# A change to a kernel

A Trainium2 kernel in Tile. Each change is traced through the code before it is run; then its result is given, and at the end why.

## The inputs

From the reference program:

~~~python
D_MODEL = 1024
BATCH = 1
SEQ = 1024
DEPTH = 2
GRID_W = 64
CTX_LEN = 256
HEAD_DIM = 64
ATT_Q_HEADS = 8
ATT_KV_HEADS = 2
ATT_GROUP = ATT_Q_HEADS // ATT_KV_HEADS
ATT_WIDTH = ATT_Q_HEADS * HEAD_DIM
KV_WIDTH = ATT_KV_HEADS * HEAD_DIM
WINDOW = 128
BLOCK = 128
ROPE_BASE = 10000.0
ROPE_PAIRS = HEAD_DIM // 4
CONV_WIDTH = 512
CONV_TAPS = 31
DN_HEADS = 4
DN_HEAD_DIM = 128
DN_WIDTH = DN_HEADS * DN_HEAD_DIM
SHORT_TAPS = 3
CHUNK = 64
BRANCH_WIDTH = 512
N_BRANCH = 3
DEEPNORM_ALPHA = (2 * DEPTH) ** 0.25
DEEPNORM_BETA = (8 * DEPTH) ** -0.25
LN_EPS = 1e-5
RMS_EPS = 1e-6
NEG_INF = -1e30
COL_NAMES = ('a_q', 'a_k', 'a_v', 'a_z', 'b_glu', 'b_z', 'c_qkv', 'c_z', 'c_a', 'c_b', 'gate')
COL_SIZES = (ATT_WIDTH, KV_WIDTH, KV_WIDTH, ATT_WIDTH, 2 * CONV_WIDTH, CONV_WIDTH,
             3 * DN_WIDTH, DN_WIDTH, 2 * DN_HEADS, 2 * DN_HEADS, N_BRANCH * D_MODEL)
IN_WIDTH = sum(COL_SIZES)
kernel_name = 'hybrid_diffusion_trunk'
~~~

The reference program's inputs, by name, type and shape:

~~~text
x: float32 [1, 1024, 1024]
c: float32 [1, 1024]
ctx: float32 [1, 256, 1024]
c_ctx: float32 [1024]
w_ada: float32 [2, 1024, 3072]
b_ada: float32 [2, 3072]
w_in: float32 [2, 1024, 7952]
a_sink: float32 [2, 8]
b_conv_w: float32 [2, 31, 512]
b_conv_b: float32 [2, 512]
b_norm_g: float32 [2, 512]
b_norm_b: float32 [2, 512]
c_conv_w: float32 [2, 3, 1536]
c_a_log: float32 [2, 2, 4]
c_dt_bias: float32 [2, 2, 4]
c_norm_g: float32 [2, 128]
w_branch: float32 [2, 3, 512, 1024]
w_out: float32 [2, 1024, 1024]
ln_g: float32 [2, 1024]
ln_b: float32 [2, 1024]
~~~

## The kernel

This version passes the check below. Parts that the changes do not touch are left out, as marked.

~~~python
from collections import deque
from contextlib import ExitStack
import numpy as np
import concourse.bass as bass
import concourse.tile as tile
from concourse import mybir
F32 = mybir.dt.float32
F32R = mybir.dt.float32r
I32 = mybir.dt.int32
AF = mybir.ActivationFunctionType
ALU = mybir.AluOpType
AX = mybir.AxisListType
PSUM = bass.MemoryType.PSUM
DRAM = bass.MemoryType.DRAM
P = 128
D = 1024
KD = 8
LCTX = 256
SEQ = 1024
T = LCTX + SEQ
NT = T // P
DEPTH = 2
TAPS = 31
# ... lines 24 to 53 left out
    starts += [off["gate"] + i * P for i in range(24)]
    starts += [off["a_k"], off["a_v"]]
    return starts, off["c_a"]
C_ID = 0
C_ONE = 128
C_BAND = 256
# ... lines 60 to 68 stand in the diff
V_NG = 40
V_NB = 44
V_CB = 48
V_CG = 52
V_C3 = 53
V_C31 = 89
V_N = 213
def constants():
    c = np.zeros((P, C_N), np.float32)
    i = np.arange(P)
    c[:, C_ID:C_ID + P] = np.eye(P)
    c[:, C_ONE:C_ONE + P] = 1.0
    kp = np.arange(384) - P
    c[:, C_BAND:C_BAND + 384] = np.where(np.abs(kp[None, :] - i[:, None]) <= P, 0.0, NEG)
    for d in range(2):
        ok = (i[:, None] <= i[None, :]) if d == 0 else (i[:, None] >= i[None, :])
# ... lines 85 to 94 stand in the diff
    ang = (pos[:, None, :] * inv[None, :, None].astype(np.float32)).astype(np.float32)
    cs, sn = np.cos(ang).astype(np.float32), np.sin(ang).astype(np.float32)
    cs4 = np.stack([cs, cs], 1).reshape(64, SEQ)
    sn4 = np.stack([-sn, sn], 1).reshape(64, SEQ)
    rope = np.stack([np.tile(cs4, (2, 1)), np.tile(sn4, (2, 1))], 1)
    return c, np.ascontiguousarray(rope.astype(np.float32))
STAGES = ['first', 'invert', 'conv', 'attention', 'ada_start', 'ada_scale', 'ada_gate']
class Trunk:
    def __init__(self, ctx, tc, I, out, dbg=None):
        self.ctx, self.tc, self.nc, self.I, self.out = ctx, tc, tc.nc, I, out
# ... lines 105 to 107 left out
        self.cst = ent(tc.tile_pool(name="cst", bufs=1))
        self.res = ent(tc.tile_pool(name="res", bufs=1))
        self.wp = ent(tc.tile_pool(name="wp", bufs=2))
        self.tp = ent(tc.tile_pool(name="tp", bufs=2))
        self.pp = ent(tc.tile_pool(name="pp", bufs=1, space=PSUM))
        self.dr = ent(tc.tile_pool(name="dr", bufs=1, space=DRAM))
        c = self.cst.tile([P, C_N], F32, name="consts")
        nc.sync.dma_start(c, I["consts"])
        self.ident = c[:, C_ID:C_ID + P]
        self.ones = c[:, C_ONE:C_ONE + P]
        self.band = c[:, C_BAND:C_BAND + 384]
# ... lines 119 to 126 stand in the diff
        nc.vector.tensor_scalar(self.om, self.ones, 1.0 / D, None, ALU.mult)
        self.pe = 0.0
        self.main = deque()
        self.active = []
        self.done = set()
# ... lines 132 to 134 left out
    def spawn(self, name, gen, wait=0.0):
        self.active.append([self.pe + wait, name, gen])
# ... lines 137 to 156 left out
    def until(self, *names):
        while not all(n in self.done for n in names):
            self.tick()
# ... lines 160 to 163 left out
    def mm(self, out, lhsT, rhs, start=True, stop=True):
        n, m = rhs.free_size(), lhsT.free_size()
        if rhs.dtype == F32R:
            c = n * (1 if n >= 256 else 4)
        else:
# ... lines 169 to 178 stand in the diff
        return self.pp.tile([P, 512], F32, tag="sd", name="sd", bufs=5)
    def phase(self, name):
        return self.tc.tile_pool(name=name, bufs=1, reuse_waits="tile")
    def rsqrt(self, y, x, t, iters=3):
        nc = self.nc
        nc.vector.tensor_scalar(t.bitcast(I32), x.bitcast(I32), 1, None, ALU.arith_shift_right)
        nc.vector.tensor_scalar(y.bitcast(I32), t.bitcast(I32), -1, 0x5F3759DF, ALU.mult, ALU.add)
        for _ in range(iters):
# ... lines 187 to 189 left out
    def load_w(self, src, k, n=P, dve=0):
        nc = self.nc
        hi, lo = [], []
        for a in range(0, k, 4):
# ... lines 194 to 197 left out
            nc.scalar.activation(h, raw, AF.Copy)
# ... lines 199 to 204 left out
    def mm3(self, out, hi, lo, rhi, rlo, k):
        n = 3 * k
        i = 0
        for kk in range(k):
            for a, b in ((hi, rhi), (hi, rlo), (lo, rhi)):
                self.mm(out, a(kk), b(kk), start=(i == 0), stop=(i == n - 1))
# ... lines 211 to 216 left out
        for c0, n in chunks:
# ... lines 218 to 220 left out
    def ada_start(self, l):
        nc, I = self.nc, self.I
        if l == 0:
# ... lines 224 to 227 left out
            nc.scalar.activation(th, cc, AF.Tanh, scale=0.5)
            nc.vector.scalar_tensor_tensor(th, th, 1.0, cc, ALU.add, ALU.mult)
            nc.vector.tensor_scalar(self.sc, th, 0.5, None, ALU.mult)
            self.rs = self.cst.tile([P, 512], F32, name="rs")
            nc.gpsimd.memset(self.rs, 0.0)
            self.nrs = 0
        A = {}
        A["vec"] = self.cst.tile([P, V_N], F32, name=f"vec{l}")
        nc.sync.dma_start(A["vec"], I["vecs"][l])
        A["a"] = self.cst.tile([P, 24, 2], F32, name=f"ada{l}")
        for n in ("s1", "us", "ub", "ga"):
            A[n] = self.cst.tile([P, KD, 2], F32, name=f"{n}_{l}")
        return A
    def ada_cols(self, l, A, j0, nj, wk):
        nc = self.nc
        w = nj * P
        rows = self.sdps()
        for s in range(2):
            for q in range(4):
                self.mm(rows[32 * q:32 * q + 2, :w], self.sc[:, 2 * q + s, :], wk(2 * q + s),
                        start=(s == 0), stop=(s == 1))
        o = (self.nrs * w) % 512
        self.nrs += 1
        rs = self.rs[:, o:o + w]
        for q in range(4):
            nc.scalar.activation(rs[32 * q:32 * q + 2, :], rows[32 * q:32 * q + 2, :w], AF.Copy)
# ... lines 254 to 262 stand in the diff
        a, q = A["a"], slice(k0, k1)
        nc.vector.tensor_scalar(A["s1"][:, q], a[:, 8 + k0:8 + k1, :], 1.0, None, ALU.add)
        if l == 0:
            nc.vector.tensor_copy(A["us"][:, q], A["s1"][:, q])
            nc.vector.tensor_copy(A["ub"][:, q], a[:, q, :])
            return
        bc = lambda v: self.vec[:, v + k0:v + k1].unsqueeze(2).to_broadcast([P, k1 - k0, 2])
        nc.vector.tensor_tensor(A["us"][:, q], A["s1"][:, q], bc(V_LNG), ALU.mult)
        nc.vector.tensor_tensor(A["ub"][:, q], A["s1"][:, q], bc(V_LNB), ALU.mult)
        nc.vector.tensor_tensor(A["ub"][:, q], A["ub"][:, q], a[:, q, :], ALU.add)
    def ada_item(self, l, A, j):
        w = self.aw.tile([P, KD, P], F32, tag="aw", name="aw")
        self.nc.sync.dma_start(w, self.I["w_ada"][l, j // 4, :, :, (j % 4) * P:(j % 4 + 1) * P])
        self.spawn(f"adac{l}_{j}", self.ada_cols(l, A, j, 1, lambda k: w[:, k, :]), 7000.0)
        yield
    def ada_gate(self, A):
        self.nc.vector.tensor_scalar(A["ga"], A["a"][:, 16:24, :], INV_ALPHA, None, ALU.mult)
    def first(self):
        nc, I = self.nc, self.I
        A = self.ada_start(0)
        self.vec = A["vec"]
        with self.phase("ada0") as ph:
            for i in range(2):
                for n in (i, i + 2):
                    w = ph.tile([P, KD, 512], F32, tag="wada", name="wada", bufs=4)
                    nc.sync.dma_start(w, I["w_ada"][0, n])
                    for _ in self.ada_cols(0, A, 4 * n, 4, lambda k: w[:, k, :]):
                        pass
                self.ada_scale(0, A, 4 * i, 4 * i + 4)
        with self.phase("fu") as ph:
            for c0, n in FULL:
                for k in range(KD):
                    x = ph.tile([P, 512], F32, tag="x", name="x", bufs=6)
                    nc.sync.dma_start(x[:, :n], I["xT"][:, k, c0:c0 + n])
                    self.write_u(ph, x[:, :n], k, c0, n, A, nc.gpsimd if k % 3 == 2 else nc.vector)
        return A
    def write_u(self, ph, x, k, c0, n, A, eng):
        nc = self.nc
        v = 1 if c0 < LCTX else 0
        s, b = A["us"][:, k, v:v + 1], A["ub"][:, k, v:v + 1]
        hi, lo = self.uhi[:, k, c0:c0 + n], self.ulo[:, k, c0:c0 + n]
        u = ph.tile([P, 512], F32, tag="u32", name="u32", bufs=2)
        nc.scalar.activation(hi, x, AF.Identity, bias=b, scale=s)
        nc.vector.tensor_scalar(u[:, :n], x, s, b, ALU.mult, ALU.add)
        eng.tensor_tensor(lo, u[:, :n], hi.bitcast(F32), ALU.subtract)
    def kv(self, l, S, ready):
# ... lines 309 to 312 left out
        def back(c0, n, r):
            ps = self.sdps()
            for i in range(n // P):
                self.tr(ps[:, i * P:(i + 1) * P], r[:, i * P:(i + 1) * P])
            s = self.tp.tile([P, 512], F32, tag="th", name="vs", bufs=3)
            nc.scalar.activation(s[:, :n], ps[:, :n], AF.Copy)
            nc.sync.dma_start(S["V"][:, c0 // P:(c0 + n) // P, :], s[:, :n].rearrange("p (t c) -> p t c", c=P))
        for grp in ((CH_C, CH_A), (CH_B,)):
            for which in range(2):
                for c0, n in grp:
# ... lines 323 to 326 left out
                    for _ in self.mm3(ps[:, :n], (kh, vh)[which], (kl, vl)[which], *self.urhs(c0, n), KD):
# ... lines 328 to 331 left out
                    if which == 0:
                        self.rope(ps, c0, n, lambda r, c0, n: nc.sync.dma_start(S["K"][:, c0:c0 + n], r))
                    else:
                        r = self.tp.tile([P, 512], F32, tag="th", name="vr", bufs=3)
                        nc.scalar.activation(r[:, :n], ps[:, :n], AF.Copy)
                        pend.append((c0, n, r))
        aw = []
        for a in range(0, KD, 4):
# ... lines 340 to 342 left out
            nc.scalar.activation(w[:, :, :16], raw, AF.Copy)
            nc.gpsimd.tensor_tensor(w[:, :, 16:], raw, w[:, :, :16].bitcast(F32), ALU.subtract)
            aw.append(w)
        self.ab = self.tp.tile([P, NT, 16], F32, tag="ab", name="ab", bufs=1)
        apend = []
# ... lines 348 to 356 stand in the diff
            for k in range(KD):
                for j, u in enumerate((rh, rl)):
                    self.mm(ps[:32, :n], aw[k // 4][:, k % 4, :], u(k), start=(k == j == 0), stop=(k == KD - 1 and j == 1))
                if k == 4 and pend:
                    back(*pend.pop(0))
# ... lines 362 to 364 left out
            r = self.tp.tile([P, 512], F32, tag="th", name="ar", bufs=3)[:32]
            nc.scalar.activation(r[:, :n], ps[:32, :n], AF.Copy)
            apend.append((c0, n, r))
        self.spawn(f"decay{l}", self.decay(l, S, aback, apend), 2000.0)
    def rope(self, ps, c0, n, sink):
        nc = self.nc
        r0 = self.tp.tile([P, 512], F32, tag="th", name="r0", bufs=3)
        nc.scalar.activation(r0[:, :n], ps[:, :n], AF.Copy)
        if c0 >= LCTX:
            r1 = self.tp.tile([P, 512], F32, tag="r1", name="r1", bufs=1)
            tb = self.tp.tile([P, 2, 512], F32, tag="rtab", name="rtab", bufs=1)
# ... lines 376 to 381 left out
    def decay(self, l, S, aback, apend):
        nc, I = self.nc, self.I
# ... lines 384 to 386 left out
        ab = self.ab
        C = {}
        W = NT * 8
        def col(name, n=8):
            C[name] = self.cst.tile([P, NT, n], F32, tag=name, name=name)
            return C[name]
        def tmp(name):
            return self.cst.tile([P, NT, 8], F32, tag=name, name=name)
        sm = self.cst.tile([P, 2, 8], F32, tag="sm", name="sm")
        nc.sync.dma_start(sm, I["dec"][l].unsqueeze(0).to_broadcast([P, 2, 8]))
# ... lines 397 to 399 left out
        nc.vector.tensor_tensor(t, ab[:, :, 0:8], sm[:, 1, :].unsqueeze(1).to_broadcast([P, NT, 8]), ALU.add)
        nc.scalar.activation(e, t, AF.Abs)
        nc.scalar.activation(e, e, AF.Exp, scale=-1.0)
# ... lines 403 to 414 left out
        nc.vector.tensor_tensor(t, t, na.unsqueeze(1).to_broadcast([P, NT, 8]), ALU.mult)
        nc.vector.tensor_scalar(g, t, -1.0, -120.0, ALU.mult, ALU.max)
        be = col("beta")
        nc.scalar.activation(e, ab[:, :, 8:16], AF.Exp, scale=-1.0)
# ... lines 419 to 421 left out
        ps = self.sdps()
        gv = ps[:, 0:W].rearrange("p (t c) -> p t c", c=8)
        gl = ps[:, W:2 * W]
        for d in range(2):
            self.mm(gv[:, :, 4 * d:4 * d + 4], self.cum[d], g[:, :, 4 * d:4 * d + 4])
        self.mm(gl, self.ones, g.rearrange("p t c -> p (t c)"))
# ... lines 428 to 437 left out
        pt = self.sdps()
        self.tr(pt[:W, :P], fl(gc))
# ... lines 440 to 443 left out
        col("rq", 4)
        self.C = C
    def cgran(self, l, ph, H, which, h):
        nc = self.nc
        while which == 0 and h >= 2 and f"d1{l}_{h - 2}" not in self.done:
# ... lines 449 to 455 stand in the diff
        def sink(ps, c0, n):
            o = 1 + c0 if c0 < LCTX else 2 + c0
            nc.scalar.activation(pre[:, o:o + n], ps[:, :n], AF.Copy)
        yield from self.proj(l, g, chunks, sink)
        a, b = (0, 1281) if full else (257, 1281)
        hh = ph.tile([P, 1281], F32, tag="ch", name="ch", bufs=2)
        w = lambda j: self.vec[:, V_C3 + g * 3 + j:V_C3 + g * 3 + j + 1]
        nc.scalar.activation(hh[:, a:b], pre[:, a:b], AF.Copy, scale=w(0))
        nc.vector.scalar_tensor_tensor(hh[:, a:b], pre[:, a + 1:b + 1], w(1), hh[:, a:b], ALU.mult, ALU.add)
        nc.vector.scalar_tensor_tensor(hh[:, a:b], pre[:, a + 2:b + 2], w(2), hh[:, a:b], ALU.mult, ALU.add)
        th = ph.tile([P, 1281], F32, tag="cth", name="cth", bufs=1)
        nc.scalar.activation(th[:, a:b], hh[:, a:b], AF.Tanh, scale=0.5)
        if which == 2:
            nc.vector.scalar_tensor_tensor(hh, th, 1.0, hh, ALU.add, ALU.mult)
            H["v"] = hh
# ... lines 471 to 476 stand in the diff
                continue
            n = (tb - ta) * P
            nc.vector.scalar_tensor_tensor(
                KQ[:, ta:tb, which, :], th[:, o:o + n].rearrange("p (t j) -> p t j", j=P), 1.0,
                hh[:, o:o + n].rearrange("p (t j) -> p t j", j=P), ALU.add, ALU.mult)
# ... lines 482 to 504 stand in the diff
            nc.vector.memset(x, 1.0)
            nc.vector.tensor_scalar(x[:, 0, :], sv[:, 0, :], 4.0 * RMS_EPS, None, ALU.add)
            nc.vector.tensor_scalar(x[:, 1, 2:], sv[:, 1, 2:], 4.0 * RMS_EPS, None, ALU.add)
        self.rsqrt(y, x, tt)
        nc.vector.tensor_scalar(C["rq"][:, :, h], y[:, 1, :], P ** -0.5, None, ALU.mult)
        nc.vector.tensor_tensor(tt[:, 0, :], y[:, 0, :], y[:, 0, :], ALU.mult)
        for d in range(2):
            nc.vector.tensor_tensor(C["betap"][:, :, 4 * d + h], C["beta"][:, :, 4 * d + h], tt[:, 0, :], ALU.mult)
        nc.vector.scalar_tensor_tensor(x[:, 0, :], x[:, 0, :], 0.5, y[:, 0, :], ALU.mult, ALU.mult)
        for ta, tb in ((0, 5), (5, 10)):
            E, M = {}, {}
# ... lines 516 to 522 stand in the diff
                for t in range(ta, tb):
                    nc.scalar.activation(E[d][:, t - ta, :], E[d][:, t - ta, :], AF.Exp, bias=C["ngc"][:, t, c:c + 1])
            yield 4000.0
            for t in range(ta, tb):
                w = 2 if t >= tq0 else 1
                gp = self.sdps()
                gv = gp[:, :w * P].rearrange("p (w j) -> p w j", j=P)
                self.mm(gp[:, :w * P], KQ[:, t, 0, :], KQ[:, t, 0:w, :].rearrange("p w j -> p (w j)"))
                for d in range(2):
                    c = 4 * d + h
                    nc.vector.scalar_tensor_tensor(
                        M[d][:, t - ta, 0:w, :], gv, C["betap"][:, t, c:c + 1],
                        E[d][:, t - ta, :].unsqueeze(1).to_broadcast([P, w, P]), ALU.mult, ALU.mult)
                yield 800.0
            for d in range(2):
                if need or ta > 0:
                    nc.sync.dma_start(S["ME"][d, ta:tb, :, h].rearrange("t p w j -> p t w j"), M[d])
                else:
                    nc.sync.dma_start(S["ME"][d, 0:2, :, h, 0].rearrange("t p j -> p t j"), M[d][:, 0:2, 0, :])
                    nc.sync.dma_start(S["ME"][d, 2:tb, :, h].rearrange("t p w j -> p t w j"), M[d][:, 2:])
                for b in range(4):
                    dst = S["PB"][d, h // 2, h % 2, ta:tb, b].rearrange("t j i -> j t i")
                    nc.sync.dma_start(dst, M[d][32 * b:32 * b + 32, :, 0, 32 * b:32 * b + 32])
        for ta, tb in ((0, 2), (2, 6), (6, 10)):
            pk, pv = self.sdps(), self.sdps()
            KV = ph.tile([P, 4, 2, P], F32, tag="KV", name="KV", bufs=1)[:, :tb - ta]
            for t in range(ta, tb):
                o = t * P if t < 2 else t * P + 1
                self.tr(pk[:, (t - ta) * P:(t - ta + 1) * P], KQ[:, t, 0, :])
                self.tr(pv[:, (t - ta) * P:(t - ta + 1) * P], hh[:, o:o + P])
            nc.scalar.activation(KV[:, :, 0, :], pk[:, :(tb - ta) * P].rearrange("p (t j) -> p t j", j=P), AF.Copy)
            for t in range(ta, tb):
                nc.scalar.activation(KV[:, t - ta, 1, :], pv[:, (t - ta) * P:(t - ta + 1) * P], AF.Copy,
                                     scale=x[:, 0, t:t + 1])
# ... lines 557 to 563 left out
    def invert(self, l, S):
        nc = self.nc
        with self.phase(f"inv{l}") as ph:
            for d in range(2):
                eng = nc.vector
                M = ph.tile([80, 2, 32, 32], F32, tag=f"iM{d}", name="iM")
# ... lines 570 to 572 left out
                nc.sync.dma_start(M.rearrange("p s j i -> p s (j i)"),
# ... lines 574 to 576 left out
                for st in range(31):
# ... lines 578 to 580 left out
                    tv = tm[:, :, :na * ni].rearrange("p s (a i) -> p s a i", i=ni)
                    eng.tensor_tensor(tv, U[:, :, a0:a1, j:j + 1].to_broadcast([80, 2, na, ni]),
                                      M[:, :, j:j + 1, i0:i1].to_broadcast([80, 2, na, ni]), ALU.mult)
                    eng.tensor_tensor(U[:, :, a0:a1, i0:i1], U[:, :, a0:a1, i0:i1], tv, ALU.subtract)
                nc.scalar.activation(V, U.rearrange("p s a i -> p s i a"), AF.Copy)
                for q, X in ((0, U), (1, V)):
                    nc.sync.dma_start(S["UB"][q, d].rearrange("s h t b j i -> (h t b) s (j i)"),
                                      X.rearrange("p s j i -> p s (j i)"))
    def delta2(self, l, S, ph, wait):
        order = [list(range(NT)), [1, 0] + list(range(NT - 1, 1, -1))]
        U = {}
        names = []
        self.scanned = [0, 0]
        for d in range(2):
            self.spawn(f"prep{l}_{d}", self.d2prep(l, S, ph, d, order[d], U), wait)
            self.spawn(f"scan{l}_{d}", self.d2scan(l, S, ph, d, order[d], U), wait + 1)
            names += [f"prep{l}_{d}", f"scan{l}_{d}"]
        return names
    def four(self, lhsT, rhs):
        ps = self.sdps()
        pv = ps.rearrange("p (h j) -> p h j", j=P)
        for h in range(4):
            self.mm(pv[:, h, :], lhsT(h), rhs(h))
        return pv
    def d2prep(self, l, S, ph, d, order, U):
# ... lines 606 to 609 left out
        def prod(pv, lhsT, rhs):
            for h in range(4):
                self.mm(pv[:64, h, :], lhsT(h), rhs(h))
# ... lines 613 to 620 left out
        def put(i, dst, src, sign=1.0):
            if i:
                nc.scalar.activation(dst, src, AF.Copy, scale=sign)
            else:
                nc.vector.tensor_scalar(dst, src, sign, None, ALU.mult)
        for s, t in enumerate(order):
            while self.scanned[d] < s - 1:
                yield 200.0
            mm = ph.tile([P, 4, P], F32, tag="m", name="m", bufs=2)
            nc.sync.dma_start(mm, S["ME"][d, t, :, :, 0])
            ud = []
            for q in range(2):
# ... lines 633 to 635 left out
                nc.gpsimd.tensor_tensor(u.rearrange("p h (b i) -> p h b i", i=32),
                                        c.unsqueeze(2).to_broadcast([P, 4, 4, 32]),
                                        self.bd.rearrange("p (b i) -> p b i", i=32).unsqueeze(1).to_broadcast(
                                            [P, 4, 4, 32]), ALU.mult)
                ud.append(u)
                if q == 0:
                    uh = ph.tile([P, 4, 2, 32], F32, tag="uh", name="uh", bufs=2)
                    nc.gpsimd.tensor_tensor(uh, c.unsqueeze(2).to_broadcast([P, 4, 2, 32]),
                                            blocks(self.bd, H1).unsqueeze(1).to_broadcast([P, 4, 2, 32]), ALU.mult)
# ... lines 645 to 647 left out
            nc.scalar.activation(mh.rearrange("p h (b i) -> p h b i", i=32), mm.rearrange(
                "p h (b i) -> p h b i", i=32)[:, :, H1[0]:H1[1] + 1:2, :], AF.Copy)
            yield 1000.0
            pv = self.sdps().rearrange("p (q h j) -> p q h j", q=2, h=4)
# ... lines 652 to 656 left out
            pv = self.sdps().rearrange("p (q h j) -> p q h j", q=2, h=4)
# ... lines 658 to 669 left out
            pv = self.sdps().rearrange("p (q h j) -> p q h j", q=2, h=4)
            prod(pv[:, 0], lambda h: mm[:, h, a], lambda h: ut[:, h, b])
            put(0, z2[a], pv[:64, 0], -1.0)
            yield GAP
            pv = self.sdps().rearrange("p (q h j) -> p q h j", q=2, h=4)
# ... lines 675 to 678 left out
    def d2scan(self, l, S, ph, d, order, U):
# ... lines 680 to 682 left out
        for s, t in enumerate(order):
# ... lines 684 to 696 left out
            if s < NT - 1:
# ... lines 698 to 703 left out
            X = vt
            o = None
            if s:
                ks = self.four(lambda h: kT[:, h, :], lambda h: St[:, h, :])
                for h in range(4):
                    nc.vector.scalar_tensor_tensor(X[:, h, :], ks[:, h, :], cc("nege", h), vt[:, h, :], ALU.mult, ALU.add)
                yield 200.0
                if want:
# ... lines 712 to 714 left out
                    for h in range(4):
                        nc.scalar.activation(o[:, h, :], qs[:, h, :], AF.Copy, scale=cc("egc", h))
# ... lines 717 to 719 left out
            nc.scalar.activation(vh, vp, AF.Copy)
            yield GAP
            if s < NT - 1:
# ... lines 723 to 731 left out
            if want:
                aq = ld("aq", S["ME"][d, t, :, :, 1])
                av = self.four(lambda h: aq[:, h, :], lambda h: vh[:, h, :])
# ... lines 735 to 742 left out
    def dn_out(self, l, S, ph):
        nc, C = self.nc, self.C
        batches = ((0, 2), (2, 6), (6, 10)) if l < DEPTH - 1 else ((2, 6), (6, 10))
        for ta, tb in batches:
# ... lines 747 to 749 left out
            ss, x, y, tt = (c[:, i, :n, :] for i in range(4))
            for t in range(ta, tb):
# ... lines 752 to 756 left out
                for h in range(4):
                    nc.scalar.activation(o1[:, h, :], o[:, h, :], AF.Square, accum_out=ss[:, t - ta, h:h + 1])
# ... lines 759 to 761 left out
            nc.vector.tensor_tensor(x, x, ss, ALU.mult)
            nc.vector.tensor_scalar(x, x, 1.0 / P, RMS_EPS, ALU.mult, ALU.add)
            self.rsqrt(y, x, tt)
            nc.vector.scalar_tensor_tensor(y, y, 0.5, rq, ALU.mult, ALU.mult)
            yield 16000.0
            for t, o in zip(range(ta, tb), ot):
# ... lines 768 to 770 left out
                ps = self.sdps()
                for h in range(4):
                    self.tr(ps[:, h * P:(h + 1) * P], o[:, h, :])
# ... lines 774 to 776 left out
                nc.vector.scalar_tensor_tensor(yc, ps.rearrange("p (h j) -> p h j", j=P), self.vec[:, V_CG:V_CG + 1], z,
                                               ALU.mult, ALU.mult)
                nc.sync.dma_start(S["Y"][2, :, :, t * P:(t + 1) * P].rearrange("h p j -> p h j"), yc)
    def att_q(self, l, S, i):
        return self.proj(l, G_AQ + i, FULL if l < DEPTH - 1 else XONLY, lambda ps, c0, n: self.rope(
            ps, c0, n, lambda r, c0, n: self.nc.sync.dma_start(S["Q"][i, :, c0:c0 + n], r)))
    def glu(self, l, S, i):
        nc = self.nc
        bh, bl = self.load_w(self.I["w_main"][l, G_BB + i], KD)
        ah, al = self.load_w(self.I["w_main"][l, G_BA + i], KD)
        for c0, n in FULL if l < DEPTH - 1 else XONLY:
            pb = self.mmps()
            yield from self.mm3(pb[:, :n], bh, bl, *self.urhs(c0, n), KD)
            th = self.tp.tile([P, 512], F32, tag="th", name="bth", bufs=3)
            nc.scalar.activation(th[:, :n], pb[:, :n], AF.Tanh, scale=0.5)
            pa = self.mmps()
            yield from self.mm3(pa[:, :n], ah, al, *self.urhs(c0, n), KD)
            nc.vector.scalar_tensor_tensor(th[:, :n], th[:, :n], 1.0, pa[:, :n], ALU.add, ALU.mult)
            nc.sync.dma_start(S["H"][i, :, c0:c0 + n], th[:, :n])
    def gain(self, l, S, r, i):
        nc = self.nc
        def sink(ps, c0, n):
            th = self.tp.tile([P, 512], F32, tag="th", name="fth", bufs=3)
            nc.scalar.activation(th[:, :n], ps[:, :n], AF.Tanh, scale=0.5)
# ... lines 801 to 803 left out
    def gate(self, l, S, r, m):
        nc = self.nc
        def sink(ps, c0, n):
            th = self.tp.tile([P, 512], F32, tag="th", name="gth", bufs=3)
            nc.scalar.activation(th[:, :n], ps[:, :n], AF.Tanh, scale=0.5)
            nc.sync.dma_start(S["G"][r, m, :, c0:c0 + n], th[:, :n])
        return self.proj(l, G_GATE + r * 8 + m, FULL if l < DEPTH - 1 else XONLY, sink, r * 8 + m >= 7)
    def attention(self, l, S, ph):
        nc, I = self.nc, self.I
        nsink = ph.tile([P, 8], F32, name="nsink")
        nc.sync.dma_start(nsink, I["sink"][l:l + 1].to_broadcast([P, 8]))
        nc.vector.tensor_scalar(nsink, nsink, -1.0, None, ALU.mult)
        zero = ph.tile([P, LCTX], F32, name="zero")
        nc.gpsimd.memset(zero, 0.0)
        last = []
        for g in range(2):
            K1 = ph.tile([P, T], F32R, tag="K1", name="K1")
            K2 = ph.tile([P, T], F32R, tag="K2", name="K2")
            for c0, n in FULL:
                ks = ph.tile([P, 640], F32, tag="ks", name="ks", bufs=2)
                for q in range(2):
                    nc.sync.dma_start(ks[64 * q:64 * q + 64, :n], S["K"][64 * g:64 * g + 64, c0:c0 + n])
                nc.scalar.activation(K1[:, c0:c0 + n], ks[:, :n], AF.Copy)
                nc.vector.tensor_tensor(K2[:, c0:c0 + n], ks[:, :n], K1[:, c0:c0 + n].bitcast(F32), ALU.subtract)
            VH = ph.tile([P, NT, P], F32R, tag="VH", name="VH")
            vs = ph.tile([P, NT, 64], F32, tag="ks", name="vs", bufs=2)
            nc.sync.dma_start(vs, S["V"][:, :, 64 * g:64 * g + 64])
            nc.scalar.activation(VH[:, :, 0:64], vs, AF.Copy, scale=0.5)
            nc.vector.scalar_tensor_tensor(VH[:, :, 64:128], vs, 0.5, VH[:, :, 0:64].bitcast(F32),
                                           ALU.mult, ALU.subtract)
            for t in range(0 if l < DEPTH - 1 else 2, NT):
                name = f"at{l}_{g}_{t}"
                if len(last) >= 2:
                    self.until(last[-2])
                self.spawn(name, self.att_unit(ph, S, g, t, K1, K2, VH, nsink[:, 4 * g:4 * g + 4], zero))
                last.append(name)
            self.until(*last)
    def att_unit(self, ph, S, g, t, K1, K2, VH, nsink, zero):
        nc = self.nc
        bt = [] if t < 2 else [x for x in (t - 1, t, t + 1) if 2 <= x < NT]
# ... lines 844 to 853 left out
        nc.scalar.activation(Q, qs, AF.Copy)
        nc.vector.tensor_tensor(Q[64:128], qs[64:128], Q[64:128].bitcast(F32), ALU.subtract)
        Pt = [ph.tile([P, 640], F32, tag="Pt", name="Pt", bufs=8) for _ in range(4)]
        yield 4500.0
        pc = None
        for j in range(4):
            q = Q[:, j, :]
            if j % 2 == 0:
                pc = self.sdps()
            o = pc[:, (j % 2) * 256:(j % 2) * 256 + 256]
            self.mm(o, q, K1[:, 0:LCTX], start=True, stop=False)
            self.mm(o, q, K2[:, 0:LCTX], start=False, stop=True)
            mj = m0 if nb else mx
            nc.vector.tensor_tensor_reduce(Pt[j][:, 0:LCTX], o, zero, 1.0, -3e38, ALU.add, ALU.max, mj[:, j:j + 1])
            if nb:
                pb = self.sdps()
                k0 = bt[0] * P
                self.mm(pb[:, :nb], q, K1[:, k0:k0 + nb], start=True, stop=False)
                self.mm(pb[:, :nb], q, K2[:, k0:k0 + nb], start=False, stop=True)
# ... lines 873 to 878 left out
        for j in range(4):
            nc.scalar.activation(Pt[j][:, :nk], Pt[j][:, :nk], AF.Exp, bias=negm[:, j:j + 1], scale=0.125,
# ... lines 881 to 887 left out
        po = self.sdps()
        prev = None
        for i, kt in enumerate(keys + [None]):
            if kt is not None:
                pt = self.sdps()
                for j in range(4):
                    self.tr(pt[:, j * P:(j + 1) * P], Pt[j][:, i * P:(i + 1) * P])
            if prev:
                k, hi, lo = prev
                self.mm(po, VH[:, k, :], hi, start=(i == 1), stop=False)
                self.mm(po, VH[:, k, :], lo, start=False, stop=(i == len(keys)))
            if kt is not None:
                hi = ph.tile([P, 512], F32R, tag="PTh", name="PTh", bufs=3)
                lo = ph.tile([P, 512], F32R, tag="PTl", name="PTl", bufs=3)
                nc.scalar.activation(hi, pt, AF.Copy)
# ... lines 903 to 907 left out
        nc.scalar.activation(ob, po[64:128, :], AF.Copy)
        nc.vector.tensor_tensor(oo, po[0:64, :], ob, ALU.add)
        zt = ph.tile([64, 512], F32, tag="zt", name="zt", bufs=1)
        hc = lambda a: a.rearrange("i (e c) t -> (i e) c t", e=2)[4 * g:4 * g + 4, :, t * P:(t + 1) * P].rearrange(
            "h c t -> c h t")
# ... lines 913 to 939 stand in the diff
        need = l < DEPTH - 1
        o0 = 0 if need else 271
        N = 1295
        vec = self.vec
        cps = [(0, 512), (512, 512), (1024, 271)] if need else [(271, 512), (783, 512)]
# ... lines 945 to 956 left out
        nc.vector.tensor_scalar(om, self.ones, 1.0 / 512, None, ALU.mult)
        s = total(cv, "s1")
        yield 25000.0
        for a, n in cps:
            ps = self.sdps()
            self.mm(ps[:, :n], om, s[:, a:a + n])
            for i in range(4):
                nc.vector.tensor_tensor(cv[i][:, a:a + n], cv[i][:, a:a + n], ps[:, :n], ALU.subtract)
            yield 1000.0
        s = ph.tile([P, N], F32, tag="sum", name="s2")
        for i in range(4):
            sq = s if i == 0 else ph.tile([P, N], F32, tag="sq", name="sq")
            nc.scalar.activation(sq[:, o0:], cv[i][:, o0:], AF.Square)
# ... lines 970 to 977 stand in the diff
            self.mm(ps[:, :n], om, s[:, a:a + n])
            nc.vector.tensor_scalar(xv[:, :n], ps[:, :n], LN_EPS, None, ALU.add)
            self.rsqrt(rs[:, a:a + n], xv[:, :n], tv[:, :n])
        for i in range(4):
            nc.gpsimd.tensor_tensor(cv[i][:, o0:], cv[i][:, o0:], rs[:, o0:], ALU.mult)
            th = ph.tile([P, N], F32, tag="sum", name="thh")
            hq = ph.tile([P, N], F32, tag="sq", name="hq")
            gb = ph.tile([P, 4], F32, tag="gb", name="gb", bufs=2)
            for q, (v, f) in enumerate(((V_NG, 0.5), (V_NB, 0.5), (V_NG, 0.25), (V_NB, 0.25))):
                nc.vector.tensor_scalar(gb[:, q:q + 1], vec[:, v + i:v + i + 1], f, None, ALU.mult)
            nc.scalar.activation(th[:, o0:], cv[i][:, o0:], AF.Tanh, bias=gb[:, 1:2], scale=gb[:, 0:1])
            nc.scalar.activation(hq[:, o0:], cv[i][:, o0:], AF.Identity, bias=gb[:, 3:4], scale=gb[:, 2:3])
            nc.vector.scalar_tensor_tensor(hq[:, o0:], th[:, o0:], 1.0, hq[:, o0:], ALU.add, ALU.mult)
            zt = ph.tile([P, T], F32, tag="zt", name="zt")
            t0 = 0 if need else LCTX
            nc.sync.dma_start(zt[:, t0:], S["Z"][1, i, :, t0:])
# ... lines 994 to 996 left out
            nc.sync.dma_start(S["Y"][1, i, :, t0:], zt[:, t0:])
    def merge(self, l, S, ph, c0, n):
        nc, I = self.nc, self.I
        acc = ph.tile([P, KD, 512], F32, tag="xp", name="acc", bufs=2)
        def split(r):
            ys = []
            for i in range(4):
# ... lines 1004 to 1007 left out
                nc.scalar.activation(hi[:, :n], y[:, :n], AF.Copy)
# ... lines 1009 to 1011 left out
        for r in range(3):
            ys = split(r)
            for m in range(8):
                wh, wl = self.load_w(I["w_branch"][l, r, m], 4, P, 3)
                gt = self.tp.tile([P, 512], F32, tag="th", name="gt", bufs=3)
# ... lines 1017 to 1026 left out
                if r == 2:
                    hi, lo = self.uhi[:, m, c0:c0 + n], self.ulo[:, m, c0:c0 + n]
                    nc.scalar.activation(hi, am, AF.Copy, scale=0.5)
                    nc.vector.scalar_tensor_tensor(lo, am, 0.5, hi.bitcast(F32), ALU.mult, ALU.subtract)
    def finish(self, l, S, ph, A, xsrc, nxt, c0, n):
        nc, I = self.nc, self.I
# ... lines 1033 to 1035 left out
        for m in range(8):
# ... lines 1037 to 1041 left out
            nc.vector.scalar_tensor_tensor(xp[:, m, :n], ps[:, :n], A["ga"][:, m, v:v + 1], xr, ALU.mult, ALU.add)
# ... lines 1043 to 1046 left out
        self.spawn(f"ln{l}_{c0}", self.norm(l, S, ph, nxt, c0, n, xp, sm), 3000.0)
    def norm(self, l, S, ph, nxt, c0, n, xp, sm):
        nc = self.nc
        last = l == DEPTH - 1
        vec, om = self.vec, self.om
        ps = self.sdps()
        self.mm(ps[:, :n], om, sm)
        for m in range(8):
            xm = xp[:, m, :n]
            nc.vector.tensor_tensor(xm, xm, ps[:, :n], ALU.subtract)
            sq = sm if m == 0 else ph.tile([P, 512], F32, tag="sq", name="sq", bufs=1)[:, :n]
            nc.scalar.activation(sq, xm, AF.Square)
            if m:
                nc.gpsimd.tensor_tensor(sm, sm, sq, ALU.add)
        yield 14000.0
        ps = self.sdps()
        self.mm(ps[:, :n], om, sm)
        xt = self.tp.tile([P, 2, 512], F32, tag="rtab", name="xt", bufs=1)
        xv, tv = xt[:, 0, :n], xt[:, 1, :n]
        rs = ph.tile([P, 512], F32, tag="rs", name="rs")[:, :n]
        nc.vector.tensor_scalar(xv, ps[:, :n], LN_EPS * INV_ALPHA ** 2, None, ALU.add)
        self.rsqrt(rs, xv, tv)
        for m in range(8):
            xm = xp[:, m, :n]
            nc.vector.tensor_tensor(xm, xm, rs, ALU.mult)
            if not last:
                self.write_u(ph, xm, m, c0, n, nxt, nc.gpsimd if m % 3 == 2 else nc.vector)
            if c0 >= LCTX:
                xo = ph.tile([P, 512], F32, tag="xo", name="xo")[:, :n]
                nc.scalar.activation(xo, xm, AF.Identity, bias=vec[:, V_LNB + m:V_LNB + m + 1],
                                     scale=vec[:, V_LNG + m:V_LNG + m + 1])
                dst = self.out[:, m, c0 - LCTX:c0 - LCTX + n] if last else S["X"][:, m, c0:c0 + n]
                nc.sync.dma_start(dst, xo)
    def scratch(self, l):
        def t(name, shape):
            return self.dr.tile(list(shape), F32, name=f"{name}{l}")
        return {
            "V": t("sV", (P, NT, P)), "K": t("sK", (P, T)), "GC": t("sGC", (NT * 8, P)),
            "KQ": t("sKQ", (NT, P, 4, 2, P)), "KV": t("sKV", (NT, P, 4, 2, P)),
            "ME": t("sME", (2, NT, P, 4, 2, P)),
            "PB": t("sPB", (2, 2, 2, NT, 4, 32, 32)), "UB": t("sUB", (2, 2, 2, 2, NT, 4, 32, 32)),
            "O": t("sO", (2, NT, P, 4, P)), "Y": t("sY", (3, 4, P, T)), "Z": t("sZ", (3, 4, P, T)),
            "G": t("sG", (3, 8, P, T)), "CV": t("sCV", (4, P, 1295)), "Q": t("sQ", (4, P, T)),
            "H": t("sH", (4, P, T)), "X": t("sX", (P, 8, T)),
# ... lines 1091 to 1094 left out
    def layers(self, layers):
        nc = self.nc
        A = self.first()
        xsrc = self.I["xT"]
        Sn = self.scratch(0)
        self.add("kv0", self.kv(0, Sn, lambda c: True))
        for l in range(layers):
# ... lines 1102 to 1108 stand in the diff
                    adas = [(f"ada{l}_{j}", self.ada_item(l, A, j)) for j in range(16, 24) if l == 0]
                    if not last:
                        adas += [(f"ada{l + 1}_{j}", self.ada_item(l + 1, An, j)) for j in range(24)]
                    gates = [(f"g{l}_{r}_{m}", self.gate(l, S, r, m)) for r in range(3) for m in range(8)]
# ... lines 1113 to 1119 stand in the diff
                    for item in items:
                        self.add(*item)
                        if adas and not item[0].startswith(f"g{l}_"):
                            self.add(*adas.pop(0))
# ... lines 1124 to 1141 stand in the diff
                    self.spawn(f"cf{l}", self.conformer(l, S, p2), 8000.0)
                    self.until(f"do{l}", f"cf{l}", f"g{l}_2_7")
                while self.active or self.main:
                    self.tick()
            if l == 0:
                self.ada_gate(A)
# ... lines 1148 to 1150 left out
            with self.phase(f"tl{l}") as ph:
                for c0, n in (XONLY if last else FULL):
                    self.add(f"mg{l}_{c0}", self.merge(l, S, ph, c0, n))
                    self.add(f"fi{l}_{c0}", self.finish(l, S, ph, A, xsrc, An, c0, n))
                if not last:
                    Sn = self.scratch(l + 1)
                    self.add(f"kv{l + 1}", self.kv(l + 1, Sn, lambda c, l=l: f"ln{l}_{c[0]}" in self.done))
                self.until(*(f"ln{l}_{c[0]}" for c in (XONLY if last else FULL)))
            xsrc = S["X"]
            for k, d in self.dbg.items():
                if int(k[-1]) == l:
                    a = S[k[:-1]]
                    nc.sync.dma_start(*((d[:, :, LCTX:], a[:, :, LCTX:]) if k[0] == 'X' else (d, a)))
            A = An
def layout(inputs):
    f = {k: np.asarray(v) for k, v in inputs.items()}
    starts, ab = granule_columns()
    def kmajor(w):
        return np.ascontiguousarray(w.reshape(w.shape[0] // P, P, w.shape[1]).transpose(1, 0, 2))
# ... lines 1170 to 1176 left out
    a["w_ab"] = np.stack([kmajor(wi[l][:, ab:ab + 16]) for l in range(L)])
# ... lines 1178 to 1185 left out
    for l in range(L):
        v[l, :, V_BADA:V_BADA + 24] = col(f["b_ada"][l])
# ... lines 1188 to 1191 left out
        v[l, :, V_CB:V_CB + 4] = col(f["b_conv_b"][l])
        v[l, :, V_CG:V_CG + 1] = col(f["c_norm_g"][l])
        v[l, :, V_C3:V_C3 + 36] = f["c_conv_w"][l].reshape(3, 12, P).transpose(2, 1, 0).reshape(P, 36)
        v[l, :, V_C31:V_C31 + 124] = f["b_conv_w"][l].reshape(TAPS, 4, P).transpose(2, 1, 0).reshape(P, 124)
# ... lines 1196 to 1200 left out
def kernel(**inputs):
# ... lines 1202 to 1204 left out
    arrays, I = {}, {}
    for name, a in layout(inputs).items():
        arrays[f"in_{name}_dram"] = a
        I[name] = nc.dram_tensor(f"in_{name}_dram", a.shape, mybir.dt.from_np(a.dtype), kind="ExternalInput").ap()
# ... lines 1209 to 1215 left out
~~~

## The check

Each version is built for the chip and then run in the instruction-level simulator with its race detector on. The run must end, and the outputs must be finite and agree with the reference within bounds. A version can fail by a data race, a semaphore race, a deadlock, NaN or inf, wrong values, a read of memory that it has not written, or a refusal by the build. The simulator fills memory that was never written with NaN and refuses most reads of bytes that still belong to an earlier tile. Tile gives a tile its slot at its first write; tiles of one tag take their slots in the order in which the code first writes them, while other ready work may be reordered; a deadlock over slots is found when the kernel is built.

## Change 1, to the kernel above

~~~diff
--- before.py
+++ after.py
@@ -60,9 +60,7 @@
 C_CUM = 640
 C_NEG = 896
 C_BD = 1152
-C_SEL = 1280
-C_S16 = 1282
-C_N = 1298
+C_N = 1280
 V_BADA = 0
 V_LNG = 24
 V_LNB = 32
@@ -85,10 +83,6 @@
         c[:, C_CUM + d * P:C_CUM + (d + 1) * P] = ok
         c[:, C_NEG + d * P:C_NEG + (d + 1) * P] = np.where(ok, 0.0, NEG)
     c[:, C_BD:C_BD + P] = (i[:, None] // 32 == i[None, :] // 32)
-    for v in range(2):
-        c[:, C_SEL + v] = (i % 32 == v)
-    for v in range(16):
-        c[:, C_S16 + v] = (i % 16 == v)
     inv = 10000.0 ** (-np.arange(16, dtype=np.float32) / 16)
     n = np.arange(SEQ)
     pos = np.stack([n // 64, n % 64], 0).astype(np.float32)
@@ -119,8 +113,6 @@
         self.cum = [c[:, C_CUM + d * P:C_CUM + (d + 1) * P] for d in range(2)]
         self.neg = [c[:, C_NEG + d * P:C_NEG + (d + 1) * P] for d in range(2)]
         self.bd = c[:, C_BD:C_BD + P]
-        self.sel = c[:, C_SEL:C_SEL + 2]
-        self.sel16 = c[:, C_S16:C_S16 + 16]
         self.uhi = self.res.tile([P, KD, T], F32R, name="uhi")
         self.ulo = self.res.tile([P, KD, T], F32R, name="ulo")
         self.om = self.cst.tile([P, P], F32, name="om1024")
@@ -169,10 +161,10 @@
             c = 4 * max(n, m) / (4 if m <= 32 else 1)
         self.pe += c / 2.4 + 3
         self.nc.tensor.matmul(out, lhsT, rhs, start=start, stop=stop)
-    def tr(self, out, x):
+    def tr(self, out, x, p0=0):
         self.pe += 110
-        p = x.shape[0]
-        self.nc.tensor.transpose(out, x, self.ident[:p, :p])
+        p = p0 + x.shape[0]
+        self.nc.tensor.transpose(out, x, self.ident[p0:p, p0:p])
     def mmps(self):
         return self.pp.tile([P, 512], F32, tag="mm", name="mm", bufs=3)
     def sdps(self):
@@ -254,9 +246,11 @@
         yield 2500.0
         cols = self.sdps()
         for q in range(nj):
-            self.mm(cols[:, 2 * q:2 * q + 2], rs[:, q * P:(q + 1) * P], self.sel)
-        nc.vector.tensor_tensor(A["a"][:, j0:j0 + nj, :], cols[:, 0:2 * nj].rearrange("p (j v) -> p j v", v=2),
-                                A["vec"][:, V_BADA + j0:V_BADA + j0 + nj].unsqueeze(2).to_broadcast([P, nj, 2]),
+            self.tr(cols[:, q * P:(q + 1) * P], rs[:, q * P:(q + 1) * P])
+        a = A["a"][:, j0:j0 + nj, :]
+        nc.vector.tensor_reduce(a, cols[:, :w].rearrange("p (j q v) -> p j v q", q=4, v=32)[:, :, 0:2, :], axis=AX.X,
+                                op=ALU.add)
+        nc.vector.tensor_tensor(a, a, A["vec"][:, V_BADA + j0:V_BADA + j0 + nj].unsqueeze(2).to_broadcast([P, nj, 2]),
                                 ALU.add)
     def ada_scale(self, l, A, k0, k1):
         nc = self.nc
@@ -348,9 +342,9 @@
         def aback(c0, n, r):
             ps = self.sdps()
             for i in range(n // P):
-                self.mm(ps[:, i * 16:(i + 1) * 16], r[:, i * P:(i + 1) * P], self.sel16[:32])
-            nc.vector.tensor_copy(self.ab[:, c0 // P:(c0 + n) // P, :],
-                                  ps[:, :n // 8].rearrange("p (t c) -> p t c", c=16))
+                self.tr(ps[:, i * 32:(i + 1) * 32], r[:, i * P:(i + 1) * P])
+            nc.vector.tensor_reduce(self.ab[:, c0 // P:(c0 + n) // P, :],
+                                    ps[:, :n // 4].rearrange("p (t w c) -> p t c w", w=2, c=16), axis=AX.X, op=ALU.add)
         for c0, n in FULL:
             ps = self.mmps()
             rh, rl = self.urhs(c0, n)
@@ -449,7 +443,7 @@
             yield "blocked"
         g = (G_CK, G_CQ, G_CV)[which] + h
         chunks = XONLY if which == 1 and l == DEPTH - 1 else FULL
-        pre = ph.tile([P, 1283], F32, tag="pre", name="pre", bufs=2)
+        pre = ph.tile([P, 1283], F32, tag="pre", name="pre", bufs=1)
         full = len(chunks) == 3
         for z in ((0,) if full else ()) + (257, 1282):
             nc.gpsimd.memset(pre[:, z:z + 1], 0.0)
@@ -471,6 +465,7 @@
             return
         if which == 0:
             H["KQ"] = ph.tile([P, NT, 2, P], F32, tag="KQ", name="KQ", bufs=2)
+            H["ss"] = ph.tile([P, 2, NT], F32, tag="ss", name="ss", bufs=2)
         KQ = H["KQ"]
         for ta, tb, o in ((0, 2, 0), (2, NT, 257)):
             if not full and ta == 0:
@@ -482,23 +477,32 @@
         sq = ph.tile([P, NT, P], F32, tag="cth", name="csq", bufs=1)
         t0 = 0 if full else 2
         nc.scalar.activation(sq[:, t0:, :], KQ[:, t0:, which, :], AF.Square)
-        self.spawn(f"ss{l}_{h}_{which}", self.norms(H, which, sq, t0), 9000.0)
-    def norms(self, H, which, sq, t0):
-        if which == 0:
-            H["ss"] = self.sdps()
+        self.spawn(f"ss{l}_{h}_{which}", self.norms(ph, H, which, sq, t0), 9000.0)
+    def norms(self, ph, H, which, sq, t0):
+        rows = self.sdps()
         for t in range(t0, NT):
-            self.mm(H["ss"][:, which * NT + t:which * NT + t + 1], sq[:, t, :], self.ones[:, 0:1])
-        return
-        yield
+            q, s = t % 4, t // 4
+            self.mm(rows[32 * q:32 * q + 32, s * P:(s + 1) * P], self.ones[:, 0:32], sq[:, t, :])
+        r = ph.tile([P, 3, P], F32, tag="ssr", name="ssr", bufs=2)
+        for s in range(3):
+            a, b = max(t0 - 4 * s, 0) * 32, min(NT - 4 * s, 4) * 32
+            self.nc.scalar.activation(r[a:b, s, :], rows[a:b, s * P:(s + 1) * P], AF.Copy)
+        yield 1500.0
+        cols = self.sdps()
+        for s in range(3):
+            a, b = max(t0 - 4 * s, 0) * 32, min(NT - 4 * s, 4) * 32
+            self.tr(cols[:, s * P + a:s * P + b], r[a:b, s, :], a)
+        self.nc.vector.tensor_copy(H["ss"][:, which, t0:], cols[:, 32 * t0:32 * NT].rearrange(
+            "p (t j) -> p t j", j=32)[:, :, 0])
     def delta1(self, l, S, ph, H, h):
         nc, C = self.nc, self.C
         need = l < DEPTH - 1
         tq0 = 0 if need else 2
         KQ, hh, ss = H["KQ"], H["v"], H["ss"]
-        x = ph.tile([P, 2, NT], F32, tag="nx", name="nx", bufs=2)
-        y = ph.tile([P, 2, NT], F32, tag="ny", name="ny", bufs=2)
-        tt = ph.tile([P, 2, NT], F32, tag="nt", name="nt", bufs=2)
-        sv = ss[:, 0:2 * NT].rearrange("p (w t) -> p w t", t=NT)
+        x = ph.tile([P, 2, NT], F32, tag="nx", name="nx", bufs=1)
+        y = ph.tile([P, 2, NT], F32, tag="ny", name="ny", bufs=1)
+        tt = ph.tile([P, 2, NT], F32, tag="nt", name="nt", bufs=1)
+        sv = ss
         if need:
             nc.vector.tensor_scalar(x, sv, 4.0 * RMS_EPS, None, ALU.add)
         else:
@@ -516,7 +520,7 @@
             for d in range(2):
                 c = 4 * d + h
                 E[d] = ph.tile([P, 5, P], F32, tag="E", name="E", bufs=2)
-                M[d] = ph.tile([P, 5, 2, P], F32, tag="M", name="M", bufs=3)
+                M[d] = ph.tile([P, 5, 2, P], F32, tag="M", name="M", bufs=2)
                 src = S["GC"].rearrange("(t c) i -> c t i", c=8)[c, ta:tb]
                 nc.sync.dma_start(E[d], src.unsqueeze(0).to_broadcast([P, 5, P]))
                 nc.gpsimd.tensor_tensor(E[d], E[d], self.neg[d].unsqueeze(1).to_broadcast([P, 5, P]), ALU.add)
@@ -913,27 +917,26 @@
         nc.sync.dma_start(zt.rearrange("c (h t) -> c h t", h=4), hc(S["Z"][0]))
         nc.gpsimd.tensor_tensor(oo, oo, zt, ALU.mult)
         nc.sync.dma_start(hc(S["Y"][0]), oo.rearrange("c (h t) -> c h t", h=4))
-    def conv(self, l, S, ph):
+    def conv(self, l, S, ph, i):
         nc = self.nc
         need = l < DEPTH - 1
         vec = self.vec
         N = 1295
-        hw = ph.tile([P, 4 * TAPS], F32, name="hw")
-        nc.vector.tensor_scalar(hw, vec[:, V_C31:V_C31 + 4 * TAPS], 0.5, None, ALU.mult)
-        for i in range(4):
-            h = ph.tile([P, 1325], F32, tag="h", name="h", bufs=1)
+        with self.tc.high_priority(-20000):
+            hw = ph.tile([P, TAPS], F32, tag="hw", name="hw", bufs=2)
+            nc.vector.tensor_scalar(hw, vec[:, V_C31 + i * TAPS:V_C31 + (i + 1) * TAPS], 0.5, None, ALU.mult)
+            h = ph.tile([P, 1325], F32, tag="h", name="h")
             for a, b in (((0, 15),) if need else ()) + ((271, 286), (1310, 1325)):
                 nc.gpsimd.memset(h[:, a:b], 0.0)
             if need:
                 nc.sync.dma_start(h[:, 15:15 + LCTX], S["H"][i, :, 0:LCTX])
             nc.sync.dma_start(h[:, 286:1310], S["H"][i, :, LCTX:])
-            w = lambda j: hw[:, i * TAPS + j:i * TAPS + j + 1]
             for a, b in ((0, 432), (432, 864), (864, N)) if need else ((271, 612), (612, 953), (953, N)):
                 c = ph.tile([P, 432], F32, tag="c", name="c", bufs=2)
                 c = c[:, :b - a]
-                nc.scalar.activation(c, h[:, a:b], AF.Identity, bias=vec[:, V_CB + i:V_CB + i + 1], scale=w(0))
+                nc.scalar.activation(c, h[:, a:b], AF.Identity, bias=vec[:, V_CB + i:V_CB + i + 1], scale=hw[:, 0:1])
                 for j in range(1, TAPS):
-                    nc.vector.scalar_tensor_tensor(c, h[:, a + j:b + j], w(j), c, ALU.mult, ALU.add)
+                    nc.vector.scalar_tensor_tensor(c, h[:, a + j:b + j], hw[:, j:j + 1], c, ALU.mult, ALU.add)
                 nc.sync.dma_start(S["CV"][i, :, a:b], c)
     def conformer(self, l, S, ph):
         nc = self.nc
@@ -970,8 +973,8 @@
             if i:
                 nc.gpsimd.tensor_tensor(s[:, o0:], s[:, o0:], sq[:, o0:], ALU.add)
         rs = ph.tile([P, N], F32, tag="rs", name="rs")
-        xv = ph.tile([P, 512], F32, tag="xv", name="xv")
-        tv = ph.tile([P, 512], F32, tag="tv", name="tv")
+        xt = self.tp.tile([P, 2, 512], F32, tag="rtab", name="xt", bufs=1)
+        xv, tv = xt[:, 0, :], xt[:, 1, :]
         yield 22000.0
         for a, n in cps:
             ps = self.sdps()
@@ -1102,7 +1105,7 @@
             S = Sn
             last = l == DEPTH - 1
             self.vec = A["vec"]
-            with self.phase(f"aw{l}") as self.aw:
+            with self.phase(f"aw{l}") as self.aw, self.phase(f"bg{l}") as bg:
                 with self.phase(f"d1{l}") as ph:
                     Hs = [{} for _ in range(4)]
                     An = None if last else self.ada_start(l + 1)
@@ -1113,7 +1116,7 @@
                     items = []
                     for h in range(4):
                         items += [(f"c{l}_{h}_{w}", self.cgran(l, ph, Hs[h], w, h)) for w in range(3)]
-                        items += [(f"aq{l}_{h}", self.att_q(l, S, h)), (f"glu{l}_{h}", self.glu(l, S, h))]
+                        items += [(f"glu{l}_{h}", self.glu(l, S, h)), (f"aq{l}_{h}", self.att_q(l, S, h))]
                     items += gates[:7]
                     items += [(f"z{l}_{r}_{i}", self.gain(l, S, r, i)) for r in range(3) for i in range(4)]
                     items += gates[7:]
@@ -1124,18 +1127,18 @@
                     for h in range(4):
                         self.until(*(f"c{l}_{h}_{w}" for w in range(3)), *(f"ss{l}_{h}_{w}" for w in range(2)))
                         self.until(f"d1{l}_{h - 1}" if h else f"decay{l}")
+                        if h:
+                            self.until(f"glu{l}_{h - 1}")
+                            self.conv(l, S, bg, h - 1)
                         self.spawn(f"d1{l}_{h}", self.delta1(l, S, ph, Hs[h], h), 5000.0)
-                    self.until(*(f"d1{l}_{h}" for h in range(4)))
+                    self.until(*(f"d1{l}_{h}" for h in range(4)), f"glu{l}_3")
                 self.invert(l, S)
-                self.until(f"glu{l}_3")
-                with self.phase(f"bg{l}") as bg:
-                    with self.tc.high_priority(-20000):
-                        self.conv(l, S, bg)
-                    with self.phase(f"d2{l}") as ph:
-                        self.until(*self.delta2(l, S, ph, 75000.0))
-                    self.until(f"aq{l}_3", f"z{l}_0_3")
-                    with self.phase(f"at{l}") as ph:
-                        self.attention(l, S, ph)
+                self.conv(l, S, bg, 3)
+                with self.phase(f"d2{l}") as ph:
+                    self.until(*self.delta2(l, S, ph, 75000.0))
+                self.until(f"aq{l}_3", f"z{l}_0_3")
+                with self.phase(f"at{l}") as ph:
+                    self.attention(l, S, ph)
                 self.until(f"z{l}_2_3")
                 with self.phase(f"do{l}") as p1, self.phase(f"cf{l}") as p2:
                     self.spawn(f"do{l}", self.dn_out(l, S, p1), 8000.0)
~~~

### Trace

1. Hunks in order.
- Constants: `C_SEL`, `C_S16`, `self.sel`, `self.sel16` removed; `C_N` 1298 to 1280.
- `tr` gains `p0`; identity becomes `self.ident[p0:p, p0:p]`.
- `ada_cols`: selector matmul replaced by transposes into `cols` (tag `sd`) plus `tensor_reduce`.
- `aback`: same replacement, with 32-column transposes.
- `cgran`: `pre` bufs 2 to 1; `H["ss"]` becomes an SBUF tile, bufs 2.
- `norms`: `rows` and `cols` in PSUM, new tile `ssr` [P,3,P], bufs 2.
- `delta1`: `nx`, `ny`, `nt` bufs 1; `sv = ss`; `M` bufs 3 to 2.
- `conv`: one channel `i` per call; `hw` per call, bufs 2.
- `conformer`: `xv`, `tv` move to tag `rtab`.
- `layers`: pool `bg` opens with `aw`; `glu` precedes `aq`; `conv` calls are interleaved with `delta1`.

2. `ada_cols`. `rs` is zeroed by `nc.gpsimd.memset(self.rs, 0.0)`, and only rows 32q and 32q+1 are rewritten. Transposing block j puts `rs[r, j*128+p]` at `cols[p, j*128+r]`. With nj=4, w=512: `(j q v)` = 4·4·32 = 512 columns, exactly one bank. With nj=1: 128 columns. The view `p j v q` cut to v 0:2 and reduced over q sums rows v, 32+v, 64+v, 96+v, which is what `i % 32 == v` selected. The output `a` is [P,nj,2]. Could later transposes destroy earlier ones in the bank? The Trainium skill, PSUM — Partial Sum Buffer, states that a first-flagged write clears bits, not data, so packed non-accumulating transposes are sound. All column blocks are written before the reduce reads them. Closed.

3. `aback`. `r` is [32, n], so `p0=0`, identity [0:32, 0:32], output [128, 32] at columns i·32. For n=512, i=0..3 fills columns 0..127 and `n // 4` = 128. For n=256 it fills 0..63 and `n // 4` = 64. `(t w c)` gives column 32t+16w+c, and the sum over w adds row c (hi) and row c+16 (lo), matching `i % 16 == v` on 32 rows. The values agree.

4. `norms`, matmuls. For t0=0: t=0 gives q=0,s=0; t=5 gives q=1,s=1; t=9 gives q=1,s=2. Each writes `rows[32q:32q+32, s*128:(s+1)*128]` with K=128 and M=32, so these are column tiles with starts 0/32/64/96. `ada_cols` already writes at `rows[32 * q:...]`. Each matmul is start and stop, so nothing accumulates. Every row of the block holds the per-token sum over partitions.

5. `norms`, copies. For t0=0: s=0 gives a,b = 0,128; s=1 gives 0,128; s=2 gives 0, min(2,4)·32 = 64. For t0=2 (last layer, which=1): s=0 gives 64,128; s=1 gives 0,128; s=2 gives 0,64. These are exactly the written blocks: t=2,3 at rows 64..127, and t=8,9 at rows 0..63. No unwritten PSUM is read.

6. `norms`, transposes. Block t lands at column s·128+32q = 32t, so column 32t holds the sums of tile t. The copy reads `cols[:, 32*t0:320]` at j=0: 10 values, or 8 from column 64. All are written: s=0 covers a..128, s=1 covers 128..256, s=2 covers 256..320. For a=64 the identity `ident[64:128, 64:128]` starts on the same partition as `r[64:128]`, so the operand starts agree.

7. Do these three transposes share a bank from different row tiles? `cols = self.sdps()` is one [P,512] fp32 tile, one bank. The row extent of each transpose is the partition range of `r[a:b, s, :]`.
- t0=0: rows 0..127, 0..127, 0..63. Every one starts at row 0 and overlaps the previous one.
- t0=2: s=0 uses rows 64..127 and writes columns 64..127 on all 128 output partitions; s=1 uses rows 0..127 and writes columns 128..255; s=2 uses rows 0..63 and writes columns 256..319.
So in layer 1, for which=1, the s=0 and s=2 transposes run on disjoint row tiles (64,0) and (0,0) of the same 64-row size and write every quadrant of one bank. The Trainium skill, PSUM — Partial Sum Buffer, states that different row tiles cannot access one bank at the same time, that software must synchronise them, and that two such writes were measured to collide. What orders them? The three write disjoint columns, so no data dependence joins them. Tile gives two TensorE instructions on one bank queue order only, which does not cover different row tiles. No wait on the s=0 transpose stands in `norms`. Each transpose waits only for its ScalarE copy into `r`, and all three copies are traced before the `yield`, so they can all be finished. The full-row s=1 transpose is traced between them, but it carries no semaphore either, and s=0 against s=1 is itself a change of row tile start on the same bank. This is reached for every head h=0..3 of layer 1, because `chunks = XONLY if which == 1 and l == DEPTH - 1` makes `full` false and `t0` 2. The finding is an unsynchronised pair of row-tile writes into one PSUM bank.

8. `H["ss"]` reads. With `need`, `x` reads all of [P,2,10], written by both `norms` at t0=0. Otherwise `sv[:, 0, :]` and `sv[:, 1, 2:]` are read, matching `H["ss"][:, which, t0:]`. `until(... f"ss{l}_{h}_{w}")` precedes the spawn of `delta1`. Slot reuse with bufs 2: head h's `ss` is first written after `cgran`, which is blocked until `d1_{h-2}` is done. No cycle forms.

9. Reduced bufs. `pre`: all readers (`activation` and two `scalar_tensor_tensor`) are traced in the same generator before the next `cgran` memsets, provided `add` runs items one after another; those lines are left out. `nx/ny/nt`: `until(d1_{h-1})` precedes the next spawn, so the last reader of `x` is already traced. `M`: two live per group; the second group's writes need the first group's DMAs to `ME` and `PB`, which depend only on the first group. These serialise without a cycle.

10. `conv`. `until(f"glu{l}_{h - 1}")` precedes `conv(h-1)`, so the `S["H"][i]` writes are traced first; `conv(3)` follows `until(..., glu_3)`. `hw[:, j]` now holds taps `V_C31 + i*31 + j`, as before. `h` keeps one slot from the pool default. The memsets and DMAs cover 0..1325 when `need`, and 271..1325 otherwise, where reads start at a=271. `bg` now lives through `d1` and `do/cf`: about 5300+3456+256 bytes, roughly 9 KiB. Freed: `pre` 5132, `M` 5120, `xv/tv` 4096; added: `ssr` 3072. The full total cannot be formed from the printed lines, so a space refusal stays open.

11. `rtab` in `conformer`. `xt` is first written after `yield 22000.0`. A `rope` or `norm` tile of this tag traced during that gap could contend for the single slot, but all `aq` items are done before attention and `norm` runs later. `xv` is written before `rsqrt` reads it in each chunk.

12. Weighing. Values, coverage and slots check out. Space is possible but unquantified. The row-tile transposes of step 7 occur on every schedule in layer 1, with no wait between them; the doubt is whether the intervening full-row transpose separates them. The forecast is a PSUM bank conflict in `norms` at t0=2.

Verdict before the run: it fails with a data race (chance of passing: 42 in 100).

### Result

The version failed with a data race.

~~~text
PsumBankConflict: PSUM bank conflict (core 0): PE WRITE(sd_17169) and the earlier PE WRITE(sd_17169) both use PSUM bank 0, partitions 0-31, and nothing orders them: the earlier instruction is PE instruction #8577 and engine PE is only synchronized with PE instructions through #8567. PSUM collision: two Tensor Engine matmuls from different row tiles (stationary operands at SBUF partitions 64 and 0, tiling mode 64x128) write the same PSUM bank quadrant (partitions 0-127 and 0-127) without ordering. The PE array runs different row tiles of one tiling mode concurrently; on trn2 this is NRT error 1004 (PSUM_COLLISION) at 4 or more fp32 columns per matmul and silently wrong sums at 1-2 columns.
Prior Instruction I-17170 :  PE Matmult wait:S[Activation_49]>=1444 out=[dt.float32@sd_17169_set+64:[[512, 128], [1, 64]]] in=[dt.float32@consts_72_set+81984:[[1280, 64], [1, 64]], dt.float32@ssr_17156_set+24576:[[384, 64], [1, 128]]] start_tensor_calc=True stop_tensor_calc=True is_transpose=True tile_size=(64, 128) tile_position=(64, 0)  update:S[PE_49]++1
Current Instruction I-17172 :  PE Matmult wait:S[Activation_49]>=1446 out=[dt.float32@sd_17169_set+256:[[512, 128], [1, 64]]] in=[dt.float32@consts_72_set:[[1280, 64], [1, 64]], dt.float32@ssr_17156_set+256:[[384, 64], [1, 128]]] start_tensor_calc=True stop_tensor_calc=True is_transpose=True tile_size=(64, 128) tile_position=(0, 0)  update:S[PE_49]++1
~~~

## Trying a fix

Step 7 found this. The prior transpose, at position (64, 0) and sd_17169_set+64, is s=0; the current one, at (0, 0) and +256, is s=2. Both use tile_size (64, 128). Counting blocks from t0 makes every transpose start at row 0.

~~~diff
--- before.py
+++ after.py
@@ -482,16 +482,17 @@
         rows = self.sdps()
         for t in range(t0, NT):
-            q, s = t % 4, t // 4
+            q, s = (t - t0) % 4, (t - t0) // 4
             self.mm(rows[32 * q:32 * q + 32, s * P:(s + 1) * P], self.ones[:, 0:32], sq[:, t, :])
         r = ph.tile([P, 3, P], F32, tag="ssr", name="ssr", bufs=2)
-        for s in range(3):
-            a, b = max(t0 - 4 * s, 0) * 32, min(NT - 4 * s, 4) * 32
-            self.nc.scalar.activation(r[a:b, s, :], rows[a:b, s * P:(s + 1) * P], AF.Copy)
+        ns = (NT - t0 + 3) // 4
+        for s in range(ns):
+            b = min(NT - t0 - 4 * s, 4) * 32
+            self.nc.scalar.activation(r[:b, s, :], rows[:b, s * P:(s + 1) * P], AF.Copy)
         yield 1500.0
         cols = self.sdps()
-        for s in range(3):
-            a, b = max(t0 - 4 * s, 0) * 32, min(NT - 4 * s, 4) * 32
-            self.tr(cols[:, s * P + a:s * P + b], r[a:b, s, :], a)
-        self.nc.vector.tensor_copy(H["ss"][:, which, t0:], cols[:, 32 * t0:32 * NT].rearrange(
+        for s in range(ns):
+            b = min(NT - t0 - 4 * s, 4) * 32
+            self.tr(cols[:, s * P:s * P + b], r[:b, s, :])
+        self.nc.vector.tensor_copy(H["ss"][:, which, t0:], cols[:, :32 * (NT - t0)].rearrange(
             "p (t j) -> p t j", j=32)[:, :, 0])
     def delta1(self, l, S, ph, H, h):
~~~

At t0=2 the eight tiles fill two groups of 128 rows, so two full-row transposes write columns 0 to 255, and the copy takes eight values. At t0=0 the instructions stay as they were: 128, 128 and 64 rows, all from row 0. No space or slot count changes. What remains is a later fault in layer 1 or a wrong value at the end, which the early stop could have hidden; that risk looks small. Chance of passing: 86 in 100.

The patched version passed the check.

The run confirms the repair: both the conflict and the space doubt of step 10 are gone. It was not run on a chip. The patch cures the fault, since every transpose in `norms` now starts at row 0, so no two row tiles of one size with different starts are left there. It adds no wait and gives up no overlap and no part of the change; `p0` of `tr` merely stays without a caller. A separate `sdps()` tile for each row tile would also have done.

## Why change 1 failed

The deciding rule comes from the Trainium skill, PSUM — Partial Sum Buffer: different row tiles may not access one PSUM bank at the same time, and software must synchronise them. Before the change `norms` had no transpose, and `tr` always took `self.ident[:p, :p]`, at row 0. For two writes from different row tiles of one tiling mode into one bank and quadrant, the same page reports error 1004 at 4 or more fp32 columns.

The trace in hindsight. Step 7 decided it. One clause there is false: the s=1 transpose "carries no semaphore either". The two printed siblings each wait on a semaphore of the Activation engine and update one of PE, so it likely does too; what is missing is a wait on PE. Its aside on s=0 against s=1 is not what the message flags, which names one tiling mode.

The result settles step 12's doubt for the check: there the full-row transpose does not separate the pair. It also settles step 10's space doubt, since the build fitted, and the patched version passed with the same tiles. Step 9 rested on left-out lines for `add`; step 4 leaned partly on `ada_cols` doing the same.

To carry over. When a change gives TensorE matmuls or transposes operands on a partition sub-range, list each one's row start and size for every value of the loop bounds, and check that no two different row tiles of one tiling mode write the same PSUM bank quadrant without a wait or an explicit drain between them. An instruction traced in between and disjoint output columns did not order them here.
